# A change to a kernel

A Trainium2 kernel in raw Bass. Each change is traced through the code before it is run; then its result is given, and at the end why.

## The inputs

From the reference program:

~~~python
D_MODEL = 1024
BATCH = 1
SEQ = 512
DEPTH = 2
N_A_LAYERS = DEPTH // 2
N_B_LAYERS = DEPTH - N_A_LAYERS
HEAD_DIM = 64
ROPE_DIMS = HEAD_DIM // 4
ROPE_THETA = 500000.0
NORM_EPS = 1e-5
Q_BLOCK = 128
DIFF_HEADS = 6
DIFF_V_DIM = 2 * HEAD_DIM
DIFF_QK_WIDTH = DIFF_HEADS * 2 * HEAD_DIM
DIFF_V_WIDTH = DIFF_HEADS * DIFF_V_DIM
MEM_TOKENS = 256
MEM_HEADS = 4
MEM_Q_WIDTH = MEM_HEADS * HEAD_DIM
DIL_GROUPS = ((128, 1), (512, 4), (2048, 16))
DIL_HEADS = 12
DIL_BLOCK = 128
DIL_QK_WIDTH = len(DIL_GROUPS) * DIL_HEADS * HEAD_DIM
A_IN_WIDTH = 2 * DIFF_QK_WIDTH + DIFF_V_WIDTH + MEM_Q_WIDTH
B_IN_WIDTH = DIL_QK_WIDTH + MEM_Q_WIDTH
MIX_OUT_WIDTH = DIFF_V_WIDTH + MEM_Q_WIDTH
PEER_HEADS = 8
PEER_N_KEYS = 128
PEER_N_EXPERTS = PEER_N_KEYS ** 2
PEER_TOPK = 16
PEER_QUERY_DIM = 256
PEER_HALF = PEER_QUERY_DIM // 2
PEER_CHUNK = 128
kernel_name = "hybrid_diffattn_dilated_peer_yoco"
_drawn_inputs = setup_inputs
def setup_inputs(seed: int = 0) -> dict:
    key = jax.random.key(seed)
    ks = jax.random.split(key, 18)
    f32 = jnp.float32
    def nrm(k, shape, scale):
        return jax.random.normal(k, shape, f32) * scale
    def gain(k, shape):
        return 1.0 + 0.02 * jax.random.normal(k, shape, f32)
    D = D_MODEL
    return {
        "x": nrm(ks[0], (BATCH, SEQ, D), 1.0),
        "mem": nrm(ks[1], (BATCH, MEM_TOKENS, D), 1.0),
        "norm_mix": gain(ks[2], (DEPTH, D)),
        "a_w_in": nrm(ks[3], (N_A_LAYERS, D, A_IN_WIDTH), D ** -0.5),
        "a_lambda": nrm(ks[4], (N_A_LAYERS, 4, HEAD_DIM), 0.1),
        "a_subln": gain(ks[5], (N_A_LAYERS, DIFF_V_DIM)),
        "b_w_in": nrm(ks[6], (N_B_LAYERS, D, B_IN_WIDTH), D ** -0.5),
        "norm_mem": gain(ks[7], (DEPTH, D)),
        "w_mem_kv": nrm(ks[8], (DEPTH, D, 2 * MEM_Q_WIDTH), D ** -0.5),
        "w_out": nrm(ks[9], (DEPTH, MIX_OUT_WIDTH, D), MIX_OUT_WIDTH ** -0.5),
        "norm_ffn": gain(ks[10], (DEPTH, D)),
        "peer_wq": nrm(ks[11], (DEPTH, D, PEER_HEADS * PEER_QUERY_DIM), D ** -0.5),
        "peer_keys": nrm(ks[12], (DEPTH, PEER_HEADS, 2, PEER_N_KEYS, PEER_HALF), PEER_HALF ** -0.5),
        "peer_u": nrm(ks[13], (DEPTH, PEER_N_EXPERTS, D), D ** -0.5),
        "peer_v": nrm(ks[14], (DEPTH, PEER_N_EXPERTS, D), PEER_TOPK ** -0.5),
        "shared_norm": gain(ks[15], (D,)),
        "shared_w_kv": nrm(ks[16], (D, 2 * DIL_QK_WIDTH), D ** -0.5),
        "final_norm": gain(ks[17], (D,)),
    }
def setup_inputs(seed=0):
    import zlib
    import numpy as np
    out = dict(_drawn_inputs(seed))
    spreads = {}
    factors = {'a_lambda': 3.219,
     'norm_mem': 7.605,
     'shared_norm': 7.251,
     'final_norm': 8.28,
     'a_subln': 2.968,
     'norm_ffn': 2.975}
    for name, (base, spread) in spreads.items():
        noise = np.random.default_rng([zlib.crc32(name.encode()), seed]).standard_normal(out[name].shape)
        drawn = base * np.exp(spread * noise) if base else spread * noise
        out[name] = jnp.asarray(drawn.astype(out[name].dtype))
    for name, factor in factors.items():
        out[name] = (out[name] * factor).astype(out[name].dtype)
    return out
~~~

## The kernel

This version passes the check below. Parts that the changes do not touch are left out, as marked.

~~~python
import itertools
import math
from contextlib import ExitStack
import numpy as np
import concourse.bass as bass
from concourse import mybir
F32 = mybir.dt.float32
F32R = mybir.dt.float32r
BF16 = mybir.dt.bfloat16
F16 = mybir.dt.float16
U32 = mybir.dt.uint32
ALU = mybir.AluOpType
# ... lines 13 to 15 left out
P = 128
D = 1024
S = 512
M = 256
HD = 64
KC = D // P
TT = S // P
MT = M // P
# ... lines 24 to 27 left out
MEM_HEADS = 4
DIL_HEADS = 12
DIL = 4
# ... lines 31 to 57 left out
G_MIX0, G_MIX1, G_MEM0, G_MEM1, G_FFN0, G_FFN1, G_SHARED = range(7)
# ... lines 59 to 85 left out
class Stage:
# ... lines 87 to 90 left out
    def ps(self, name, shape, dt=F32):
        return self.ctx.enter_context(self.nc.psum_tensor(f"{self.name}_{name}", shape, dt))
    def sem(self, name):
        self.sems.append(self.nc.alloc_semaphore(f"{self.name}_{name}"))
# ... lines 95 to 108 left out
def value_stage(nc, name, before, w_dram, gain, n_chunks, cw, h, n_near, out, raw, next_w):
    tiles = TT
    block = Program()
    st = Stage(nc, name)
    with st.ctx:
        far_h = [st.sb("far0", [P, KC, S], F32R, side="right")]
        w = [st.sb("w0", [P, 2, KC, cw], F32R, side="right"), st.sb("w1", [P, 2, KC, cw], F32R)]
        far_h.append(st.sb("far1", [P, KC, S], F32R))
        bank = st.ps("bank", [P, 4, 512])
# ... lines 118 to 145 left out
        def product(pe, c, t):
# ... lines 147 to 152 left out
            for k in range(KC):
# ... lines 154 to 157 left out
                for s, (a, b) in enumerate(((0, hi(c)), (0, lo(c)), (1, hi(c)))):
                    mm = pe.matmul(bank[:, n % 4, 0:cw], (h if c < n_near else far_h)[a][:, k, t * P:(t + 1) * P],
# ... lines 160 to 178 left out
        def _(act):
            for c in range(1, n_chunks):
# ... lines 181 to 184 left out
                if c == 1:
                    act.wait_ge(before.x_lo_ready, 2 * TT)
                    for k in range(KC):
                        for to, fr in zip(far_h, h):
                            act.activation(to[:, k, :].rearrange("p (r j) -> p r j", r=DIL),
# ... lines 190 to 198 left out
        def _(dve):
            for c in range(n_chunks):
                for t in range(tiles):
# ... lines 202 to 205 left out
                    dve.wait_ge(summed, n + 1)
                    dve.tensor_copy(out(t, c), bank[:, n % 4, 0:cw]).then_inc(moved, 1)
    block.sems, block.load_first, block.upper, block.lower = st.sems, load_first, upper, lower
    block.first_product = lambda pe: product(pe, 0, 0)
# ... lines 210 to 218 stand in the diff
    DIL_END = EARLY + UP * PAIRS
    UNITS = DIL_END + EARLY
    DENSE = EARLY + UP * (PAIRS - 1)
    LATE = DENSE + UP + 1
    W = HD + 2
    h_hi, h_lo = h
    cos, sin = rope
# ... lines 226 to 232 stand in the diff
        return (n - EARLY) // UP, (n - EARLY) % UP
    def near_from(n):
        return P if is_dil(n) and place(n)[1] == 0 else 0
    def mem_place(n):
        u = n if n < EARLY else n - DIL_END + EARLY
        return u // 2, 2 * (u % 2)
    block = Program()
    st = Stage(nc, name)
    with st.ctx:
# ... lines 242 to 244 left out
        q_memT = st.sb("q_memT", [P, MT, S])
# ... lines 246 to 250 left out
        bias = st.sb("bias", [P, 3, 2, 2])
        rec = st.sb("rec", [P, 2, 2])
        mem_stat = st.sb("mem_stat", [P, 2 * EARLY, 2, 2, 2])
        oT = st.sb("oT", [P, 2, P])
# ... lines 255 to 262 stand in the diff
         t_moved, valued, copied, returned, inverted, o_moved, near_stored, near_loaded, shifted, cexped, combined, own,
         mem_k_loaded, mem_v_loaded) = [
            st.sem(s) for s in ("hi_ready", "lo_ready", "summed", "bank_free", "shuffled", "sin_ready", "rot_done",
                                "scored", "maxed", "biased", "exped", "turned", "t_moved", "valued", "copied",
                                "returned", "inverted", "o_moved", "near_stored", "near_loaded", "shifted", "cexped", "combined", "own",
                                "mem_k_loaded", "mem_v_loaded")]
        def score_banks(n):
            t = bank if n >= DENSE and (n - DENSE) % 2 else s_ps
            return t[:, :, :].rearrange("p h (a k) -> p h a k", a=2) if t is bank else t[:, :, :, :]
        def e_at(n):
            if n >= DENSE and (n - DENSE) % 3 == 2:
                return kq[:, (PAIRS - 2) % 2, 0:2, :].rearrange("p h (a k) -> p h a k", a=2)
            return e[:, (n - DENSE) % 3 if n >= DENSE else n % 2, :, :, :]
        def turned_for(n):
            return n - 1 if n < DENSE + 2 else n - 2
        def stat_at(n, what):
# ... lines 279 to 281 left out
            return mem_stat[:, n if n < EARLY else n - DIL_END + EARLY, :, :, what]
        @block.keep("sync")
        def _(sp):
            def load(m):
                sp.dma_start(w[:, m % 2, :, :], w_dram[m]).then_inc(w_loaded[m % 2], 16)
            def store_near(i):
                sp.wait_ge(o_moved, EARLY + UP * (i + 1))
                sp.dma_start(mix_dram[i].rearrange("(t p) c -> p t c", p=P),
                             both[:, i % 2, 0, :, :, :].rearrange("p t h c -> p t (h c)")).then_inc(near_stored, 16)
            def load_near(i):
                sp.wait_ge(near_stored, 16 * (i + 1))
                if i:
                    sp.wait_ge(combined, i)
                sp.dma_start(near[:, :, :, :].rearrange("p r h c -> p r (h c)"),
                             mix_dram[i].rearrange("(j r) c -> j r c", r=DIL)).then_inc(near_loaded, 16)
            sp.dma_start(mem_kT[:, :, :], mem_dram[:, 0, :, :]).then_inc(mem_k_loaded, 16)
            sp.dma_start(mem_v[:, :, :], mem_dram[:, 1, :, :]).then_inc(mem_v_loaded, 16)
# ... lines 299 to 308 stand in the diff
                if n == AHEAD:
                    sp.wait_ge(lo_ready, KSTEPS)
                sp.dma_start(raw[:, n, :], next_w[n]).then_inc(next_loaded[n], 16)
            store_near(PAIRS - 2)
            load_near(PAIRS - 2)
            store_near(PAIRS - 1)
        @block.keep("tensor")
        def _(pe, follow):
# ... lines 317 to 326 stand in the diff
            def scores(n):
# ... lines 328 to 334 stand in the diff
                    pe.wait_ge(exped, last + 1)
                if is_dil(n):
                    i, r = place(n)
                    if r == 0:
                        pe.wait_ge(rot_done, 6 * (i + 1))
                    first = near_from(n)
                    for hh in range(2):
                        rows = slice(hh * HD, (hh + 1) * HD)
                        pe.matmul(into[:, hh, 0, first:HALF], kq[rows, i % 2, 3, r * P:(r + 1) * P],
                                  kq[rows, i % 2, 0, (r - 1) * P + first:(r + 1) * P], start=True, stop=True,
                                  skip_group_check=True)
                    for g in (1, 2):
                        for hh in range(2):
                            rows = slice(hh * HD, (hh + 1) * HD)
                            mm = pe.matmul(into[:, hh, 1, (g - 1) * P:g * P], kq[rows, i % 2, 3 + g, r * P:(r + 1) * P],
                                           kq[rows, i % 2, g, r * P:(r + 1) * P], start=True, stop=True,
                                           skip_group_check=True)
                else:
                    hp, t = mem_place(n)
# ... lines 354 to 359 stand in the diff
                            mm = pe.matmul(into[:, hh, a, :], q_memT[rows, hp, (t + a) * P:(t + a + 1) * P],
                                           mem_kT[rows, hp, :], start=True, stop=True, skip_group_check=True)
                mm.then_inc(scored, 1)
            def output(n):
# ... lines 364 to 369 left out
                for a in range(2):
                    for b in range(alone if a == 0 else 0, 2):
                        for hh in range(2):
                            if is_dil(n):
                                i, r = place(n)
                                hv = ((a + a * b) * DIL_HEADS + 2 * i + hh) * HD
# ... lines 376 to 379 left out
                            mm = pe.matmul(oT_ps[hh * HD:(hh + 1) * HD, a, :], vv,
# ... lines 381 to 384 left out
            def turn_back(n):
# ... lines 386 to 388 left out
                for a in range(2):
                    mm = pe.transpose(o_ps[:, a, :], oT[:, a, :], ident[:, :])
# ... lines 391 to 400 left out
            for K in range(LEAD * KC):
                product(K)
            for s in range(UNITS + 3):
                for K in range(first_step(s), first_step(s + 1)):
                    product(K)
                if 0 <= s - 2 < UNITS:
                    output(s - 2)
                if s < DENSE:
                    scores(s)
                if 0 <= s - 3 < UNITS - 1:
                    turn_back(s - 3)
                if DENSE < s < UNITS - 1:
                    scores(s + 1)
                if 0 <= s - 1 < UNITS:
                    turn(s - 1)
                if s == DENSE:
                    scores(s)
                    scores(s + 1)
                if s >= UNITS - 1:
                    if s - UNITS + 1 < TURNED:
                        follow.turn_o(pe, s - UNITS + 1)
        @block.keep("scalar")
        def _(act, follow):
            def upper(K):
                m, k = K // KC, K % KC
# ... lines 426 to 438 left out
            def copy_output(n):
# ... lines 440 to 442 left out
                act.activation(oT[:, :, :], oT_ps[:, 0:2, :], ACT.Copy).then_inc(copied, 1)
# ... lines 444 to 460 left out
            for K in range(LEAD * KC):
                upper(K + KC)
            for s in range(UNITS + 3):
                if DENSE + 1 < s and s - 1 < UNITS:
                    exps(s - 1)
                if 0 <= s - 3 < UNITS:
                    copy_output(s - 3)
                if 0 <= s - 2 < UNITS:
                    move_turned(s - 2)
                if s in (UNITS, UNITS + 1):
                    follow.upper_w(act, s - UNITS)
                    follow.upper_o(act, s - UNITS)
                if 0 <= s - 1 < UNITS and s <= DENSE + 1:
                    exps(s - 1)
                for K in range(first_step(s), first_step(s + 1)):
                    if K + KC < KSTEPS:
                        upper(K + KC)
                if s >= 9 and (s - 9) % UP == 0 and (s - 9) // UP < PAIRS - 2:
                    combine((s - 9) // UP)
                if s == LATE:
                    combine(PAIRS - 2)
        @block.keep("vector")
        def _(dve, follow):
            step = Steps(dve, own)
            def lower(K):
                m, k = K // KC, K % KC
                dve.wait_ge(hi_ready, K + 1)
                dve.scalar_tensor_tensor(out=w_lo[:, m % 2, k, :], in0=w[:, m % 2, k, :], scalar=gain(m, k),
                                         in1=w_hi[:, m % 2, k, :].bitcast(F32), op0=ALU.mult,
# ... lines 490 to 496 stand in the diff
                    dve.wait_ge(rot_done, m - LEAD)
                dve.stream_shuffle(tsin[:, :], bank[:, m % 2, :], PARTNER).then_inc(shuffled, 1)
                dve.tensor_tensor(tcos[:, :], bank[:, m % 2, :], cos[:, :], ALU.mult).then_inc(bank_free, 1)
            def sines(m):
                dve.wait_ge(shuffled, m - LEAD + 1)
                dve.tensor_tensor(tsin[:, :], tsin[:, :], sin[:, :], ALU.mult).then_inc(sin_ready, 1)
            def rotate(m):
                dve.wait_ge(sin_ready, m - LEAD + 1)
                dve.wait_ge(bank_free, m + 1)
                i, slot = (m - LEAD) // 6, (m - LEAD) % 6
                if slot % 3 == 0:
                    to, crossed, straight = kq[:, i % 2, slot, :], tsin[:, :], tcos[:, :]
                else:
                    to = kq[:, i % 2, slot, :].rearrange("p (r j) -> p r j", r=DIL)
                    crossed, straight = [z[:, :].rearrange("p (j r) -> p r j", r=DIL) for z in (tsin, tcos)]
                dve.tensor_tensor(to, crossed, straight, ALU.add).then_inc(rot_done, 1)
# ... lines 513 to 533 left out
            def finish(n):
# ... lines 535 to 539 left out
                if is_dil(n):
                    i, r = place(n)
                    to = both[:, i % 2, :, r, :, 0:HD]
                else:
                    hp, t = mem_place(n)
                    to = o[:, t:t + 2, D - M + hp * P:D - M + (hp + 1) * P].rearrange("p a (h c) -> p a h c", c=HD)
                dve.tensor_tensor(to, o_ps[:, 0:2, :].rearrange("p a (h c) -> p a h c", c=HD),
                                  rec[:, :, :].unsqueeze(3).broadcast_to([P, 2, 2, HD]),
                                  ALU.mult).then_inc(o_moved, 1)
            def shift(i):
                far = both[:, i % 2, 1, :, :, :]
                dve.wait_ge(near_loaded, 16 * (i + 1))
                dve.wait_ge(o_moved, EARLY + UP * (i + 1))
# ... lines 553 to 576 left out
            def rope_turn(K):
                m = K // KC - 1
                if K % KC == 0 and 0 <= m < LEAD:
                    plain(m)
                if K % KC == 0 and m >= LEAD:
                    halves(m)
                if K % KC == 2 and m >= LEAD:
                    sines(m)
                if K % KC == 4 and m >= LEAD:
                    rotate(m)
            for K in range(KC):
                lower(K)
            for K in range(LEAD * KC):
                rope_turn(K)
                lower(K + KC)
            for s in range(UNITS + 4):
                if s in (UNITS + 2, UNITS + 3):
                    dve.wait_ge(turned, UNITS)
# ... lines 595 to 601 stand in the diff
                    finish(s - 4)
# ... lines 603 to 622 stand in the diff
                    combine_far((s - 10) // UP)
                if s == LATE:
                    shift(PAIRS - 2)
                if s == LATE + 1:
                    combine_near(PAIRS - 2)
                    combine_far(PAIRS - 2)
            dve.wait_ge(combined, PAIRS - 1)
            dve.wait_ge(o_moved, UNITS)
        def turn_last(pe):
            pe.wait_ge(copied, UNITS)
            pe.wait_ge(o_moved, UNITS - 1)
            for a in range(2):
                mm = pe.transpose(o_ps[:, a, :], oT[:, a, :], ident[:, :])
            mm.then_inc(returned, 1)
    def o_ready(pe, f):
        if f < PAIRS - 1:
            pe.wait_ge(combined, f + 1)
        elif f >= PAIRS:
            pe.wait_ge(o_moved, EARLY if f == PAIRS else UNITS)
    block.sems, block.o_ready, block.next_loaded, block.late = st.sems, o_ready, next_loaded, turn_last
    block.banks_free = lambda pe: pe.wait_ge(o_moved, UNITS)
    block.near_stored, block.near_free = (near_stored, 16 * PAIRS), (combined, PAIRS - 1)
    return block
def front_stage(nc, a, consts, x, gains, rstd, h, mem0, mem_dram, raw, next_w, split, warm):
# ... lines 647 to 661 left out
    with Stage(nc, "front") as st:
        memx = st.sb("memx", [P, MT, D])
        junk = st.sb("junk", [P, 2, D])
        ssq = st.sb("ssq", [P, MT + TT])
        mrstd = st.sb("mrstd", [P, MT])
        diag = st.sb("diag", [P, MT + TT, P])
        mem = [[st.sb(f"mem{layer}_{n}", [P, KC, M], F32R) for n in range(2)] for layer in range(2)]
        w = [st.sb(f"w{n}", [P, RW, PIECE], F32R) for n in range(2)]
        mem1 = st.sb("mem1", [P, 2, MT, M])
        dots = st.sb("dots", [P, 2])
        t_ps = st.ps("t_ps", [P, 4, 512])
        bank = st.ps("bank", [P, 4, 512])
        mem_loaded = [st.sem(f"mem_loaded{t}") for t in range(MT)]
# ... lines 675 to 694 left out
        with nc.Block() as block:
            @block.sync
            def _(sp):
# ... lines 698 to 702 left out
                for t in range(MT):
# ... lines 704 to 712 left out
                for (to, fr), sem in zip(loads, loaded):
                    sp.dma_start(to, fr).then_inc(sem, 16)
# ... lines 715 to 732 left out
            def _(pe):
                def turn_mem(f):
                    if f >= 4:
                        pe.wait_ge(mem_lo_ready[0], f - 3)
                    for t in range(MT):
# ... lines 738 to 742 left out
                def turn_x(f):
# ... lines 744 to 748 left out
                    for t in range(TT):
                        if f == 0:
                            pe.wait_ge(diag_ready, MT + t + 1)
                        mm = pe.matmul(t_ps[:, f % 4, t * P:(t + 1) * P], x[:, t, f * P:(f + 1) * P],
                                       diag[:, MT + t, :], start=True, stop=True)
                    mm.then_inc(x_turned, 1)
                def keys(layer, k):
                    pe.wait_ge(mem_lo_ready[layer], k + 1)
                    for m in range(MT):
# ... lines 758 to 763 left out
                        for s, (u, b) in enumerate(((0, 0), (1, 0), (0, 1))):
                            mm = pe.matmul(bank[:, n % 4, 0:M], w[u][:, q % RW, k * P:(k + 1) * P],
# ... lines 766 to 769 left out
                def values(layer, t):
# ... lines 771 to 773 left out
                    for k in range(KC):
# ... lines 775 to 777 left out
                        for s, (u, b) in enumerate(((0, 0), (1, 0), (0, 1))):
                            mm = pe.matmul(bank[:, n % 4, 0:M], mem[layer][b][:, k, t * P:(t + 1) * P],
# ... lines 780 to 783 left out
                for layer, turn in enumerate((turn_mem, turn_x)):
# ... lines 785 to 790 left out
                    for t in range(MT):
                        values(layer, t)
            @block.scalar
            def _(act):
# ... lines 795 to 808 left out
                def square(t):
                    act.wait_ge(x_loaded[t], 16)
                    if t == 1:
                        act.wait_ge(mem_squared, MT)
                    else:
                        act.wait_ge(x_squared_act, 1)
                    act.activation(junk[:, 1, :], x[:, t, :], ACT.Square,
                                   accum_out=ssq[:, MT + t:MT + t + 1]).then_inc(x_squared_act, 1)
# ... lines 817 to 824 left out
                act.activation(ssq[:, 0:MT], ssq[:, 0:MT], ACT.Sqrt).then_inc(mem_rooted, 1)
# ... lines 826 to 844 left out
                act.activation(ssq[:, MT:MT + TT], ssq[:, MT:MT + TT], ACT.Sqrt).then_inc(x_rooted, 1)
# ... lines 846 to 857 left out
                for (to, fr), n in zip(narrowed[2:], (5, 0)):
                    act.wait_ge(loaded[n], 16)
                    act.activation(to, fr, ACT.Copy)
# ... lines 861 to 863 left out
            def _(dve):
# ... lines 865 to 872 left out
                def square(t):
# ... lines 874 to 876 left out
                    dve.tensor_tensor_reduce(junk[:, 0, :], x[:, t, :], x[:, t, :], 1.0, 0.0, ALU.mult, ALU.add,
                                             ssq[:, MT + t:MT + t + 1]).then_inc(x_squared_dve, 1)
# ... lines 879 to 882 left out
                def take(n):
                    layer, kind, t = n // 4, n // 2 % 2, n % 2
                    to = mem0[kind][:, t, :] if layer else mem1[:, kind, t, :]
                    dve.wait_ge(summed, n + 1)
                    dve.tensor_copy(to, bank[:, n % 4, 0:M]).then_inc(taken, 1)
# ... lines 888 to 891 left out
                dve.wait_ge(mem_squared, MT)
                dve.tensor_scalar(ssq[:, 0:MT], ssq[:, 0:MT], 1.0 / D, EPS, ALU.mult, ALU.add).then_inc(mem_meaned, 1)
                dve.wait_ge(mem_rooted, 1)
                dve.reciprocal(mrstd[:, :], ssq[:, 0:MT]).then_inc(inverted, 1)
                dve.wait_ge(inverted, 1)
                dve.wait_ge(ident_loaded, 16)
                for m in range(MT):
# ... lines 899 to 915 left out
                dve.tensor_scalar(ssq[:, MT:MT + TT], ssq[:, MT:MT + TT], 1.0 / D, EPS, ALU.mult,
# ... lines 917 to 921 left out
                dve.reciprocal(rstd[:, :], ssq[:, MT:MT + TT]).then_inc(inverted, 1)
                dve.wait_ge(inverted, 2)
                for t in range(TT):
                    dve.tensor_scalar(diag[:, MT + t, :], ident[:, :], rstd[:, t:t + 1], None,
# ... lines 926 to 944 left out
                for to, fr in narrowed[:2]:
                    dve.tensor_copy(to, fr)
# ... lines 947 to 956 left out
def first_mix_stage(nc, name, ident, ident_b, causal, h, w_feat, w_tok, rope, mem, o, neg_lam, subln, raw, next_w, ss, split, warm):
    NA = DIFF_HEADS
    CW = NA * P // 2
    HALF = 2 * P
    LEAD = MT
    QMEM = 2 * NA
    ITEMS = [("mem", 0), ("mem", 1), ("q", 0), ("k", 0), ("v", 0, 0), ("q", 1), ("v", 0, 1), ("k", 1), ("v", 0, 2),
             ("v", 0, 3), ("q", 2), ("k", 2), ("q", 3), ("v", 1, 0), ("k", 3), ("v", 1, 1), ("q", 4), ("k", 4),
             ("v", 1, 2), ("v", 1, 3), ("q", 5), ("k", 5)]
    KSTEPS = len(ITEMS) * KC
# ... lines 967 to 974 left out
    UNITS = [("mem", u) for u in range(MEM_HEADS)] + [("diff", hd, t) for hd in range(NA) for t in range(TT)]
    NUNITS = len(UNITS)
    last_unit = {hd: max(n for n, u in enumerate(UNITS) if u[:2] == ("diff", hd)) for hd in range(NA)}
    QUOTA = [5, 5, 5, 6, 6, 7, 7, 7, 9, 7, 7, 8, 9, 6, 6, 6, 7, 5, 6, 6, 7, 6, 6, 5, 6]
    LAST = len(QUOTA) - 1
# ... lines 980 to 982 left out
    def first_step(s):
        return LEAD * KC + sum(QUOTA[:s])
    def is_diff(n):
        return UNITS[n][0] == "diff"
    def blocks(n):
        return UNITS[n][2] + 1 if is_diff(n) else 8
    def mem_place(n):
        u = UNITS[n][1]
# ... lines 991 to 996 left out
    st = Stage(nc, name)
    with st.ctx:
# ... lines 999 to 1004 left out
        q_memT = st.sb("q_memT", [P, MT, S])
# ... lines 1006 to 1011 left out
        bank = st.ps("bank", [P, 2, 512])
        s_ps = st.ps("s_ps", [P, 2, 512])
        t_ps = st.ps("t_ps", [P, 2, 512])
        o_ps = st.ps("o_ps", [P, 2, 512])
        w_loaded = [st.sem(f"w_loaded{u}") for u in range(2)]
        next_loaded = [st.sem(f"next_loaded{n}") for n in range(NR)]
        (v_loaded, hi_ready, lo_ready, summed, bank_free, shuffled, sin_ready, rot_done, scored, maxed, biased, exped,
         mixed, turned, t_moved, valued, inverted, o_moved, squared, meaned, rooted, normed, own) = [st.sem(s) for s in (
             "v_loaded", "hi_ready", "lo_ready", "summed", "bank_free", "shuffled", "sin_ready", "rot_done", "scored",
             "maxed", "biased", "exped", "mixed", "turned", "t_moved", "valued", "inverted", "o_moved", "squared",
             "meaned", "rooted", "normed", "own")]
        def rope_count(hd, which):
            return 2 * hd + which
# ... lines 1025 to 1033 left out
        def score_banks(n):
            return bank if n >= LAST and (n - LAST) % 2 else s_ps
# ... lines 1036 to 1054 left out
        def _(pe, follow):
            def product(K):
                i, k = K // KC, K % KC
                what = ITEMS[i]
                if k == 0 and i >= 2:
                    pe.wait_ge(bank_free, i - 1)
                if what[0] == "v":
# ... lines 1062 to 1065 left out
                    for s, (a, b) in enumerate(((h_hi, wv_hi), (h_hi, wv_lo), (h_lo, wv_hi))):
                        mm = pe.matmul(bank[:, i % 2, 0:CW], a[:, k, at], b[:, k, :],
                                       start=(k == 0 and s == 0), stop=(k == KC - 1 and s == 2))
                else:
# ... lines 1070 to 1072 left out
                    for s, (a, b) in enumerate(((w_hi, h_hi), (w_lo, h_hi), (w_hi, h_lo))):
                        mm = pe.matmul(bank[:, i % 2, :], a[:, q % 2, k, :], b[:, k, :],
# ... lines 1075 to 1077 left out
            def scores(n):
                into = score_banks(n)
                if n == LAST + 1:
                    pe.wait_ge(bank_free, len(ITEMS))
                elif n:
                    pe.wait_ge(exped, n - 1 if n > LAST else n)
                if is_diff(n):
                    _, hd, t = UNITS[n]
                    if t == 0:
                        pe.wait_ge(rot_done, 2 * (hd + 1))
                    for p in range(2):
                        pe.matmul(into[:, p, t * P:(t + 1) * P], ident_b[:, :], causal[:, :], start=True, stop=False,
                                  skip_group_check=True)
                    for p in range(2):
                        rows = slice(p * HD, (p + 1) * HD)
                        mm = pe.matmul(into[:, p, 0:(t + 1) * P], kq[rows, hd % 2, 0, t * P:(t + 1) * P],
                                       kq[rows, hd % 2, 1, 0:(t + 1) * P], start=False, stop=True,
                                       skip_group_check=True)
                else:
                    hp, t = mem_place(n)
                    if n == 0:
                        pe.wait_ge(bank_free, LEAD)
                    for a in range(2):
                        for hh in range(2):
                            rows = slice(hh * HD, (hh + 1) * HD)
                            mm = pe.matmul(into[:, hh, a * HALF:(a + 1) * HALF],
                                           q_memT[rows, hp, (t + a) * P:(t + a + 1) * P],
                                           mem_kT[rows, hp, :], start=True, stop=True, skip_group_check=True)
                mm.then_inc(scored, 1)
            def turn(n):
# ... lines 1108 to 1114 left out
                for b in range(blocks(n)):
# ... lines 1116 to 1119 left out
                    to = t_ps[:, n % 2 if is_diff(n) else b // 4, b % 4 * P:(b % 4 + 1) * P]
                    mm = pe.transpose(to, fr, ident[:, :])
                mm.then_inc(turned, 1)
            def output(n):
# ... lines 1124 to 1126 left out
                if is_diff(n):
                    _, hd, t = UNITS[n]
                    pe.wait_ge(bank_free, item_of[("v", hd // 3, t)] + 1)
                    for b in range(t + 1):
                        mm = pe.matmul(o_ps[:, n % 2, 0:P], eT[:, n % 2, b * P:(b + 1) * P],
                                       v[:, b, hd * P:(hd + 1) * P], start=b == 0, stop=b == t)
                else:
                    hp = mem_place(n)[0]
                    for a in range(2):
                        for hh in range(2):
                            for b in range(2):
                                at = (4 * hh + 2 * a + b) * P
                                mm = pe.matmul(o_ps[:, n % 2, (2 * a + hh) * P:(2 * a + hh) * P + HD],
# ... lines 1140 to 1143 left out
            for K in range(LEAD * KC):
                product(K)
            for s in range(NUNITS + 3):
                if s <= LAST:
                    for K in range(first_step(s), first_step(s + 1)):
                        product(K)
                if LAST < s < NUNITS:
                    scores(s)
# ... lines 1152 to 1157 left out
                if s < LAST:
                    scores(s)
                if 0 <= s - 2 < NUNITS and s <= ENDING:
                    turn(s - 2)
                if s == LAST:
                    scores(s)
        @block.keep("scalar")
        def _(act, follow):
# ... lines 1166 to 1206 left out
            for i in range(LEAD):
                for p in PREP_AT.get(i, ()):
                    prepare(p)
            for s in range(NUNITS + 3):
# ... lines 1211 to 1218 left out
                if s <= LAST:
# ... lines 1220 to 1223 left out
                if s == LAST:
# ... lines 1225 to 1232 left out
        def _(dve, follow):
# ... lines 1234 to 1259 left out
            def finish(n):
                dve.wait_ge(valued, n + 1)
                dve.wait_ge(inverted, n + 1)
                if is_diff(n):
                    _, hd, t = UNITS[n]
                    to = o[:, t, hd * P:(hd + 1) * P]
                    dve.tensor_scalar(to, o_ps[:, n % 2, 0:P], stat[:, n, 0, 0:1], None, ALU.mult).then_inc(o_moved, 1)
                    dve.wait_ge(o_moved, n + 1)
                    dve.tensor_tensor_reduce(junk[:, :], to, to, 1.0, 0.0, ALU.mult, ALU.add,
                                             ss[:, hd, t:t + 1]).then_inc(squared, 1)
                else:
                    hp, t = mem_place(n)
                    wide = [P, 2, 2, HD]
                    to = o[:, t:t + 2, D - M + hp * P:D - M + (hp + 1) * P].rearrange("p a (h c) -> p a h c", c=HD)
                    fr = o_ps[:, n % 2, :].rearrange("p (a h c) -> p a h c", a=2, c=P)[:, :, :, 0:HD]
                    by = stat[:, n, 0, :].rearrange("p (a h) -> p a h", a=2).unsqueeze(3).broadcast_to(wide)
                    dve.tensor_tensor(to, fr, by, ALU.mult).then_inc(o_moved, 1)
# ... lines 1277 to 1280 left out
            def normalise():
# ... lines 1282 to 1284 left out
                for hd in range(EARLY_HEADS):
                    for t in range(TT):
                        to = o[:, t, hd * P:(hd + 1) * P]
                        ins = dve.tensor_scalar(to, to, ss[:, hd, t:t + 1], None, ALU.mult)
# ... lines 1289 to 1291 left out
            def crossed(i):
# ... lines 1293 to 1296 left out
                dve.stream_shuffle(tsin[:, :], bank[:, i % 2, :], PARTNER).then_inc(shuffled, 1)
                dve.tensor_tensor(tcos[:, :], bank[:, i % 2, :], cos[:, :], ALU.mult).then_inc(bank_free, 1)
            def sines(i):
                n = turned_tiles().index(ITEMS[i])
                dve.wait_ge(shuffled, n + 1)
                dve.tensor_tensor(tsin[:, :], tsin[:, :], sin[:, :], ALU.mult).then_inc(sin_ready, 1)
            def rotate(i):
                what, hd = ITEMS[i]
                dve.wait_ge(sin_ready, turned_tiles().index(ITEMS[i]) + 1)
                dve.wait_ge(bank_free, i + 1)
                if hd >= 2:
                    dve.wait_ge(scored, last_unit[hd - 2] + 1)
                dve.tensor_tensor(kq[:, hd % 2, 0 if what == "q" else 1, :], tsin[:, :], tcos[:, :],
                                  ALU.add).then_inc(rot_done, 1)
            def plain(i):
                what = ITEMS[i]
                dve.wait_ge(summed, i + 1)
                if what[0] == "v":
                    c, t = what[1:]
                    to, fr = v[:, t, c * CW:(c + 1) * CW], bank[:, i % 2, 0:CW]
                else:
                    to, fr = q_memT[:, what[1], :], bank[:, i % 2, :]
                dve.tensor_copy(to, fr).then_inc(bank_free, 1)
# ... lines 1320 to 1334 left out
            def after_item(K):
# ... lines 1336 to 1340 left out
                if ITEMS[i][0] in "qk":
                    if K % KC == 0:
                        crossed(i)
                    if K % KC == 2:
                        sines(i)
                    if K % KC == 4:
                        rotate(i)
                elif K % KC == 0:
                    plain(i)
            for K in range(LEAD * KC):
                after_item(K)
            for s in range(NUNITS + 4):
# ... lines 1353 to 1356 left out
                if s == LAST + 2:
                    follow.lower_w(dve, 0)
                if LAST <= s - 2 < NUNITS:
# ... lines 1360 to 1362 left out
                if s <= LAST:
                    for K in range(first_step(s), first_step(s + 1)):
                        after_item(K)
                if s == LAST:
                    for K in range(KSTEPS, KSTEPS + KC):
                        after_item(K)
                if 0 <= s - 1 < LAST:
# ... lines 1370 to 1380 left out
    def o_ready(pe, f):
        if f < EARLY_HEADS:
            pe.wait_ge(normed, 1)
        elif f >= NA:
            pe.wait_ge(o_moved, UNITS.index(("mem", MEM_HEADS - 1)) + 1)
# ... lines 1386 to 1389 left out
def out_stage(nc, name, mixing, rows, ident, w_dram, q_dram, o, strided, o_gain, x_gain, x, rstd, h, ring, ss, merge, mix_dram, warm):
# ... lines 1391 to 1401 left out
    st = Stage(nc, name)
    with st.ctx:
# ... lines 1404 to 1409 left out
        bank = st.ps("bank", [P, 2, 2, 512])
# ... lines 1411 to 1572 left out
        def _(dve):
# ... lines 1574 to 1577 left out
            def head_normalise(hd):
# ... lines 1579 to 1581 left out
                for t in range(TT):
                    to = o[:, t, hd * P:(hd + 1) * P]
# ... lines 1584 to 1614 left out
            def add(t):
                for c in range(2):
                    dve.wait_ge(summed, 2 * t + c + 1)
                    to = x[:, t, half(c)]
                    dve.tensor_tensor(to, bank[:, t % 2, c, :], to, ALU.add).then_inc(added, 1)
# ... lines 1620 to 1678 left out
TD = TT - 1
SD = TD * P
NTD = SD // TB
def peer_stage(nc, name, before, ident, iota16, iota2, h, ring, src, x, rstd, rows_of, drams, warm, final=None, after=None):
# ... lines 1683 to 1692 left out
    HK = HEADS * TOPK
    HALF = D // 2
    PAIRS = HK
# ... lines 1696 to 1745 left out
    st = Stage(nc, name)
    with st.ctx:
# ... lines 1748 to 1752 left out
        with Stage(nc, name + "r") as early:
# ... lines 1754 to 1787 left out
            t_ps = early.ps("t_ps", [P, 512])
# ... lines 1789 to 1796 left out
        bank = st.ps("bank", [P, TD, 2, 512])
        turn_ps = st.ps("turn_ps", [P, 2, 512])
# ... lines 1799 to 1841 left out
        def _(sp):
# ... lines 1843 to 1872 left out
            for n in range(BLOCKS + 1):
# ... lines 1874 to 1887 left out
                if n == SUM0 + 1 and after is not None:
                    sp.wait_ge(used, 2 * PAIRS)
# ... lines 1890 to 1892 left out
                if n == FRONT + 40 and final is not None:
                    sp.wait_ge(used, PAIRS)
# ... lines 1895 to 1904 left out
        def _(pool):
# ... lines 1906 to 1909 left out
            def fetch(g):
# ... lines 1911 to 1915 left out
                table = u_rows if g < PAIRS else v_rows
                at = g % PAIRS
# ... lines 1918 to 1926 left out
        def _(pe):
# ... lines 1928 to 1953 left out
            def scores(hp):
                pe.wait_ge(taken, hp + 1)
                if hp == 0:
                    pe.wait_ge(keys_loaded, 16)
                if hp >= 2:
                    pe.wait_ge(listed, hp - 1)
                for t in range(TT):
                    mm = pe.matmul(s_ps[:, hp % 2, t, :], qT[:, hp % 2, t * P:(t + 1) * P], keysT[:, hp, :],
                                   start=True, stop=True)
                mm.then_inc(scored, 1)
# ... lines 1964 to 1983 left out
            def values(n):
# ... lines 1985 to 1989 left out
                for t in range(TD):
                    if j == 0 and t == TD - 1:
                        pe.wait_ge(taken, FRONT)
                    for s, (w, v) in enumerate(((w_hi, hi), (w_hi, lo), (w_lo, hi))):
                        for half in range(2):
                            mm = pe.matmul(bank[:, t, half, :], w[:, c % 2, b, t * P:(t + 1) * P],
# ... lines 1996 to 1999 left out
            for n in range(FRONT):
                product(n, 0)
                if 1 <= n <= NQ:
                    scores(n - 1)
# ... lines 2004 to 2009 left out
            def last_values(t, c, n):
# ... lines 2011 to 2013 left out
                for s, (w, v) in enumerate(((w_hi, hi), (w_hi, lo), (w_lo, hi))):
                    mm = pe.matmul(bank[:, t, c, :], w[:, j // CH % 2, j % CH, tokens(t)], v[:, n % NH, half(c)],
# ... lines 2016 to 2166 left out
        def _(dve):
# ... lines 2168 to 2171 left out
            def first_lists(hp):
                dve.wait_ge(scored, hp + 1)
                scores = s_ps[:, hp % 2, :, :]
                for t in range(TT):
                    step.mark(dve.max(best[:, t, hp, 0:8], scores[:, t, :]))
                settled()
                for t in range(TT):
                    step.mark(dve.max_index(best_at[:, t, hp, 0:8], best[:, t, hp, 0:8], scores[:, t, :]))
                    ins = dve.match_replace(rest[:, t, :], best[:, t, hp, 0:8], scores[:, t, :], LOWEST)
# ... lines 2181 to 2307 left out
            def use_row(g):
                row, at = grow[:, g % RG, :], g % PAIRS
                dve.wait_ge(gathered[g % RG], 16 * (g // RG + 1))
                if g < PAIRS:
# ... lines 2312 to 2341 left out
            def add_rows(a):
                if a == 0:
                    dve.wait_ge(x_loaded, 16)
                    dve.wait_ge(used, 2 * PAIRS)
# ... lines 2346 to 2348 left out
            def add_halves(t):
                for c in range(2):
                    dve.wait_ge(halves_done, 2 * (t - 1) + c + 1)
                    to = x[:, t, half(c)]
                    dve.tensor_tensor(to, bank[:, t - 1, c, :], to, ALU.add).then_inc(added, 1)
                    if final is not None:
# ... lines 2355 to 2358 left out
                        dve.tensor_tensor(acc[:, t % 2, half(c)], to, xrow[:, half(c)], ALU.mult).then_inc(gained, 1)
# ... lines 2360 to 2382 left out
            def lower_x(t):
                for b in range(2):
                    dve.wait_ge(x_hi_ready, 2 * t + b + 1)
                    to = slice(4 * b, 4 * b + 4)
                    dve.tensor_tensor(x_lo[:, to, tokens(t)], turn_ps[:, b, :].rearrange("p (f j) -> p f j", j=P),
                                      x_hi[:, to, tokens(t)].bitcast(F32), ALU.subtract).then_inc(x_lo_ready, 1)
# ... lines 2389 to 2480 left out
def trunk(nc, a, out):
    with ExitStack() as ctx:
# ... lines 2483 to 2503 left out
        mix_dram = nc.dram_tensor("near", (DIL_HEADS // 2, S, 2 * (HD + 2)), F32).ap()
        mem_dram = nc.dram_tensor("mem_kv", (P, 2, MT, M), F32).ap()
        def peer_ring(st, side=None):
# ... lines 2507 to 2512 left out
        def peer(layer, ring, before, final=None, after=None):
# ... lines 2514 to 2518 left out
        with Stage(nc, "layer0") as st:
            mem0 = [st.sb(name, [P, MT, M]) for name in ("mem_kT", "mem_v")]
# ... lines 2521 to 2544 left out
        with Stage(nc, "layer1") as st:
            mem = (st.sb("mem_kT", [P, MT, M], side="right"), st.sb("mem_v", [P, MT, M], side="right"))
            NT = 3 * DIL_HEADS * HD // P
# ... lines 2548 to 2551 left out
            with Stage(nc, "dil") as st2:
                v = st2.sb("v", [P, TT, NT * P])
                shared.append(value_stage(nc, "sv", experts, a["w_shared_v"], lambda k: gains[:, G_SHARED, k:k + 1], 6,
                                          SVW, h, 2, lambda t, c: v[:, t, c * 384:(c + 1) * 384], raw, a["w_b_mix"]))
# ... lines 2556 to 2562 stand in the diff
            peer_st = Stage(nc, "peer1")
            ring = peer_ring(peer_st)
            before = mix_out(1, mixing1, o, True, lambda f: None, ring, merge=merge)
        layer_block(nc, mixing1, before, peer(1, ring, before, (a["final"].broadcast_to([P, D]), out)))
# ... lines 2567 to 2591 left out
def layouts(inp):
    def feat(w):
        return w.reshape(KC, P, w.shape[1] // P, P).transpose(2, 1, 0, 3)
    def tok(w, cw):
        return w.reshape(KC, P, w.shape[1] // cw, cw).transpose(2, 1, 0, 3)
    def col(g):
        return g.reshape(KC, P).transpose(1, 0)
# ... lines 2599 to 2608 stand in the diff
                                                      ("norm_mem", 1), ("norm_ffn", 0), ("norm_ffn", 1))]
                          + [col(inp["shared_norm"])], axis=1),
        "subln": inp["a_subln"][0].reshape(P, 1), "lam": inp["a_lambda"].reshape(1, 4 * HD),
        "final": inp["final_norm"].reshape(1, D),
        "w_a_feat": feat(np.concatenate([a_w[:, 0:2 * dq], a_w[:, 3 * dq:]], axis=1)),
        "w_a_tok": tok(a_w[:, 2 * dq:3 * dq], 384),
        "w_b_mix": feat(np.concatenate(mix, axis=1)), "w_shared_v": tok(kv[:, nd:], 384),
# ... lines 2616 to 2638 left out
~~~

## The check

Each version is built for the chip and then run in the instruction-level simulator with its race detector on. The run must end, and the outputs must be finite and agree with the reference within bounds. A version can fail by a data race, a semaphore race, a deadlock, NaN or inf, wrong values, a read of memory that it has not written, or a refusal by the build. The simulator fills memory that was never written with NaN and refuses most reads of bytes that still belong to an earlier tile.

## Change 1, to the kernel above

~~~diff
--- before.py
+++ after.py
@@ -210,9 +210,10 @@
     return block
 def dilated_stage(nc, name, ident, ident_b, masks, h, w_dram, gain, rope, v, mem, mem_dram, o, mix_dram, raw, next_w, merge):
     HALF = 2 * P
-    LEAD = MT
+    LEAD = MT // 2
     PAIRS = DIL_HEADS // 2
-    TILES = LEAD + 6 * PAIRS
+    TURNED_TILES = LEAD + 6 * PAIRS
+    TILES = TURNED_TILES + MT - LEAD
     KSTEPS = TILES * KC
     EARLY = 2
     UP = DIL
@@ -226,7 +227,9 @@
     mem_kT, mem_v = mem
     both, near, peak, below, share, total = merge
     def first_step(s):
-        return LEAD * KC + 24 * min(s, EARLY) + 12 * max(0, min(s, DENSE) - EARLY)
+        if s > DENSE:
+            return min(KSTEPS, TURNED_TILES * KC + 3 * (s - DENSE))
+        return LEAD * KC + 24 * min(s, EARLY) + 12 * max(0, s - EARLY)
     def is_dil(n):
         return EARLY <= n < DIL_END
     def place(n):
@@ -255,8 +258,9 @@
         bank = st.ps("bank", [P, 2, 512])
         s_ps = st.ps("s_ps", [P, 2, 2, HALF])
         t_ps = st.ps("t_ps", [P, 2, 512])
-        oT_ps = st.ps("oT_ps", [P, 4, P])
-        o_ps = st.ps("o_ps", [P, 4, P])
+        out_ps = st.ps("out_ps", [P, 4, P])
+        oT_ps, o_ps = out_ps[:, 0:2, :], out_ps[:, 2:4, :]
+        late_ps = st.ps("late_ps", [P, 512])
         w_loaded = [st.sem(f"w_loaded{u}") for u in range(2)]
         next_loaded = [st.sem(f"next_loaded{n}") for n in range(NR)]
         (hi_ready, lo_ready, summed, bank_free, shuffled, sin_ready, rot_done, scored, maxed, biased, exped, turned,
@@ -299,10 +303,10 @@
             for m in range(2, TILES):
                 sp.wait_ge(lo_ready, (m - 1) * KC)
                 load(m)
+                if m >= 18 and (m - 18) % 6 == 0 and m + 2 < TILES:
+                    store_near((m - 18) // 6)
                 if m >= 19 and (m - 19) % 6 == 0 and m + 1 < TILES:
-                    store_near((m - 19) // 6)
-                if m >= 20 and (m - 20) % 6 == 0:
-                    load_near((m - 20) // 6)
+                    load_near((m - 19) // 6)
             store_near(PAIRS - 3)
             load_near(PAIRS - 3)
             for n in range(NR):
@@ -317,10 +321,11 @@
             def product(K):
                 m, k = K // KC, K % KC
                 pe.wait_ge(lo_ready, K + 1)
-                if k == 0 and m >= 2:
+                if k == 0 and 2 <= m < TURNED_TILES:
                     pe.wait_ge(bank_free, m - 1)
+                to = bank[:, m % 2, :] if m < TURNED_TILES else late_ps[:, :]
                 for s, (a, b) in enumerate(((w_hi, h_hi), (w_lo, h_hi), (w_hi, h_lo))):
-                    mm = pe.matmul(bank[:, m % 2, :], a[:, m % 2, k, :], b[:, k, :],
+                    mm = pe.matmul(to, a[:, m % 2, k, :], b[:, k, :],
                                    start=(k == 0 and s == 0), stop=(k == KC - 1 and s == 2))
                 if k == KC - 1:
                     mm.then_inc(summed, 1)
@@ -328,7 +333,7 @@
                 into = score_banks(n)
                 last = n - 2 if n > DENSE else n - 1
                 if n == DENSE + 1:
-                    pe.wait_ge(bank_free, TILES)
+                    pe.wait_ge(bank_free, TURNED_TILES)
                 elif n and is_dil(last):
                     pe.wait_ge(maxed, last + 1)
                 elif n:
@@ -354,6 +359,8 @@
                     if n == 0:
                         pe.wait_ge(bank_free, LEAD)
                         pe.wait_ge(mem_k_loaded, 16)
+                    if n == DIL_END:
+                        pe.wait_ge(bank_free, TILES)
                     for a in range(2):
                         for hh in range(2):
                             rows = slice(hh * HD, (hh + 1) * HD)
@@ -490,7 +497,10 @@
                                          op1=ALU.subtract).then_inc(lo_ready, 1)
             def plain(m):
                 dve.wait_ge(summed, m + 1)
-                dve.tensor_copy(q_memT[:, m, :], bank[:, m % 2, :]).then_inc(bank_free, 1)
+                if m < LEAD:
+                    dve.tensor_copy(q_memT[:, m, :], bank[:, m % 2, :]).then_inc(bank_free, 1)
+                else:
+                    dve.tensor_copy(q_memT[:, LEAD, :], late_ps[:, :]).then_inc(bank_free, 1)
             def halves(m):
                 dve.wait_ge(summed, m + 1)
                 if m > LEAD:
@@ -595,7 +605,7 @@
                     follow.lower_w(dve, s - UNITS - 2)
                     follow.lower_o(dve, s - UNITS - 2)
                 if s == DENSE:
-                    halves(TILES - 1)
+                    halves(TURNED_TILES - 1)
                 if 0 <= s - 1 < DENSE:
                     maximum(s - 1)
                 if 0 <= s - 4 < UNITS:
@@ -603,20 +613,23 @@
                 if s >= 10 and (s - 10) % UP == 0 and (s - 10) // UP < PAIRS - 3:
                     combine_near((s - 10) // UP)
                 for K in range(first_step(s), first_step(s + 1)):
-                    if K == KSTEPS - KC:
+                    if K == (TURNED_TILES - 1) * KC:
                         shift(PAIRS - 3)
-                    rope_turn(K)
+                    if K < TURNED_TILES * KC:
+                        rope_turn(K)
                     if K + KC < KSTEPS:
                         lower(K + KC)
                 if s == DENSE - 1:
                     combine_near(PAIRS - 3)
                     combine_far(PAIRS - 3)
                 if s == DENSE:
-                    sines(TILES - 1)
-                    rotate(TILES - 1)
+                    sines(TURNED_TILES - 1)
+                    rotate(TURNED_TILES - 1)
                     maximum(s)
                 if DENSE < s + 1 < UNITS:
                     maximum(s + 1)
+                if s == DENSE + 2:
+                    plain(TILES - 1)
                 if s >= 9 and (s - 9) % UP == 0 and (s - 9) // UP < PAIRS - 3:
                     shift((s - 9) // UP)
                 if s >= 10 and (s - 10) % UP == 0 and (s - 10) // UP < PAIRS - 3:
@@ -2556,7 +2569,7 @@
                 layer_block(nc, mixing0, before, experts, shared[0])
                 o = st.sb("o", [P, TT, D], side="right")
                 def gain(m, k):
-                    which = G_SHARED if m >= MT and (m - MT) % 6 < 3 else G_MIX1
+                    which = G_SHARED if 1 <= m <= NT * 2 and (m - 1) % 6 < 3 else G_MIX1
                     return gains[:, which, k:k + 1]
                 mixing1 = dilated_stage(nc, "ba", ident, ident_b, masks, h, a["w_b_mix"], gain, (cos, sin), v, mem, mem_dram, o,
                               mix_dram, raw, first_rows(1), merge)
@@ -2599,10 +2612,11 @@
     a_w, b_w, kv = inp["a_w_in"][0], inp["b_w_in"][0], inp["shared_w_kv"]
     dq = DIFF_HEADS * P
     nd = 3 * DIL_HEADS * HD
-    mix = [b_w[:, nd:]]
+    mix = [b_w[:, nd:nd + P]]
     for i in range(DIL_HEADS // 2):
         at = [(g * DIL_HEADS + 2 * i) * HD for g in range(3)]
         mix += [kv[:, c:c + P] for c in at] + [b_w[:, c:c + P] for c in at]
+    mix.append(b_w[:, nd + P:])
     r = {
         "x": inp["x"], "mem": inp["mem"],
         "gains": np.stack([col(inp[n][l]) for n, l in (("norm_mix", 0), ("norm_mix", 1), ("norm_mem", 0),
~~~

### Trace

1. Hunks in order.
- Constants: `LEAD = MT // 2` is 1, `TURNED_TILES` is 37, `TILES` stays 38, `KSTEPS` 304. EARLY 2, UP 4, DIL_END 26, UNITS 28, DENSE 22 and LATE 27 are unchanged.
- `first_step` gets a tail beyond DENSE.
- PSUM: `oT_ps` and `o_ps` become halves of one `out_ps`; `late_ps` is new.
- Sync: `store_near`/`load_near` move one tile earlier.
- PE: the last tile goes to `late_ps`; waits on `bank_free` use 37, and 38 before unit 26.
- DVE: `plain` for the late tile, the guard on `rope_turn`, `plain(TILES - 1)` at s = 24.
- `gain` and the weight layout are reordered to match.

2. Step schedule. first_step(0) = 8, (1) = 32, (2) = 56, (10) = 152, (21) = 284, (22) = 296, (23) = min(304, 299) = 299, (24) = 302, (25) = 304, then flat. Thus K 0..7 is the lead loop, 284..295 runs at s = 21, 296..298 at 22, 299..301 at 23 and 302..303 at 24. Every K is issued once. `lower(K + KC)` reaches 303 at K = 295 in s = 21, so the late products find `lo_ready` at 304 without needing later DVE work.

3. Weight order and gain. Tile 0 is `b_w[:, nd:nd + P]`, tiles 1..36 are six pairs of three kv and three b columns, and tile 37 is `b_w[:, nd + P:]`, which is 128 columns wide. `gain` with NT = 18 tests 1 <= m <= 36 and (m-1) % 6 < 3: m = 1..3 shared, 4..6 mix, 34..36 mix, 37 mix. The order agrees.

4. Does `bank_free` still count right? `plain(0)` gives 1, `halves(1..36)` give 37, `plain(37)` gives 38. `scores(0)` waits for 1, which covers q_memT row 0, and mem_place(0), (1) use hp 0. `plain(0)` is reached at K = 8, since rope_turn has m = 0 there. Product m = 2 waits for 1 and m = 36 for 35. `scores(23)`, the first to use `bank`, waits for 37; `halves(36)` opens DVE's s = 22. The late tile never touches `bank`.

5. Late tile. PE issues K = 303 at s = 24 and raises `summed` to 38. DVE's `plain(37)` at s = 24 waits for 38 and copies `late_ps` to row LEAD = 1. `scores(26)` goes out at PE s = 25 and waits for `bank_free` 38. mem_place(26) has u = 2, hp = 1, and that row is now written. Can this cycle? `maximum(25)` precedes `plain(37)` on DVE at s = 24 and needs `scores(25)`, issued by PE at s = 24, before the blocked unit 26. It closes by those positions.

6. Rope and kq. Pair i occupies m = 1+6i..6+6i, and both m and first_step drop by one tile together, so the rotations keep their place among the units. `rotate(36)` gives `rot_done` 36, which `scores(22)` needs with i = 5; it comes in DVE s = 22 and PE asks for it in s = 22 after its products. DVE reaches it without needing unit 22.

7. Sync queue. Stores run at m = 18, 24, 30 (36 fails 38 < 38) and loads at 19, 25, 31. At m = 18 `store_near(0)` waits for `o_moved` 6, i.e. `finish(5)` at DVE s = 9, before that step's K loop. Could DVE need tile 19 sooner? lower(152) comes at K = 144, inside s = 9 after `finish(5)`. No cycle there. The last store in the loop pair, `store_near(3)`, needs `finish(17)` at s = 21, and `shift(3)` at K = 288 lies in the s = 21 loop afterwards. The order holds.

8. PSUM space: bank 2, s_ps 2, t_ps 2, out_ps 4·128·4 = 2048 bytes = 1, late_ps 1, total 8 banks. It fits exactly. `late_ps` is written only by PE and read only by DVE after `summed`.

9. The new sharing is `oT_ps, o_ps = out_ps[:, 0:2, :], out_ps[:, 2:4, :]`. Before, each tensor was padded to a whole 2 KiB bank with only 0:2 used. Three engines now meet in one bank: PE writes oT_ps in `output` and o_ps in `turn_back`, ACT reads oT_ps in `copy_output`, and DVE reads o_ps in `finish`. All use all four quadrants. The Trainium skill's PSUM page states that two engines in one bank and quadrant at once collide even at disjoint columns, reads against reads included, and that guarding must be by bank.

10. Are those accesses ordered? For a middle trip take s = 13. PE issues `output(11)`, then `turn_back(10)`. ACT issues `copy_output(10)`, then `move_turned(11)`. DVE issues `finish(9)`. `finish(9)` reads o_ps columns after `turn_back(9)`, which PE issued at s = 12. PE's next write to the shared bank is `output(11)`, before `turn_back(10)`. By the visible pattern of `turn_last` (`copied` UNITS, `o_moved` UNITS - 1), `turn_back(10)` would wait for `o_moved` 10, but it stands after `output(11)` on PE.

11. Could another chain hold `output(11)` behind `finish(9)`? Its input is the turned block moved by `move_turned(11)`, which comes from `turn(11)` at PE s = 12, exps(11) and `maximum(11)` on DVE s = 12. DVE does `finish(8)` in that same step after `maximum(11)`, and `finish(9)` a step later. So DVE work that `output(11)` depends on precedes `finish(9)`; nothing in that chain follows it. The printed products add no such edge, since `lo_ready` runs a tile ahead.

12. ACT against DVE: `copy_output(10)` reads columns 0:2 after `output(10)`; `finish(9)` reads columns 2:4 after `turn_back(9)`. On PE both predecessors lie in s = 12, and neither reader's printed lines refer to the other. Two engines may read the bank together.

13. The guards of `output`, `turn_back`, `copy_output` and part of `finish` are left out (lines 364 to 369, 386 to 388, 440 to 442, 535 to 539). The diff alters none of them, so they are guards belonging to two separate banks. An `o_moved` wait in `output` would have had no purpose there, though it cannot be excluded from the print.

14. Does sharing also harm values through start flags? `output(n)` finishes its accumulation on PE before `turn_back(n - 1)` is issued, and a transpose overwrites. The start of one clears bits only, and no group stays open across the other. Values survive; only concurrency is at issue.

15. Operands: slices of an access pattern index as before, at most 512 columns per matmul. No refusal appears.

16. Weighing: schedule, counts, layout and near transfers close. What stays open is the merged bank, where `output(n + 1)` and `copy_output(n)` have no printed order against `finish(n - 1)`. The forecast is a PSUM bank conflict reported by the race detector, with the unseen guards as the remaining doubt.

Verdict before the run: it fails with a data race (chance of passing: 24 in 100).

### Result

The version failed with a data race.

~~~text
PsumBankConflict: PSUM bank conflict (core 0): DVE READ(ba_out_ps) and the earlier Activation READ(ba_out_ps) both use PSUM bank 6, partitions 0-31, and nothing orders them: the earlier instruction is Activation instruction #1392 and engine DVE is only synchronized with Activation instructions through #1391.
Prior Instruction I-30830 : ACT Activation wait:S[ba_returned]>=1 out=[dt.float32@ba_oT_set:[[256, 128], [1, 256]]] in=[dt.float32@ba_out_ps_set:[[512, 128], [1, 256]], 0, 1, 0] func=ActivationFunctionType.Copy  update:S[ba_copied]++1
Current Instruction I-33947 : DVE TensorTensor wait:S[ba_inverted]>=1 out=[dt.float32@layer1_o_set+768:[[4096, 128], [1024, 2], [1, 128]]] in=[dt.float32@ba_out_ps_set+256:[[512, 128], [1, 256]], dt.float32@ba_rec_set:[[4, 128], [1, 4], [0, 64]]] op=AluOpType.mult  update:S[ba_o_moved]++1
~~~

## Trying a fix

Step 12 found it: ACT's `ba_returned` >= 1 copy, instruction #1392, and DVE's `ba_inverted` >= 1 `finish` read share bank 6; DVE knows #1391. Repair: separate `oT_ps`/`o_ps` banks. `late_ps` makes nine, so tile 37 takes `bank`; serialising readers would stall against single-buffered `oT`.

~~~diff
--- before.py
+++ after.py
@@ -228,7 +228,5 @@
     both, near, peak, below, share, total = merge
     def first_step(s):
-        if s > DENSE:
-            return min(KSTEPS, TURNED_TILES * KC + 3 * (s - DENSE))
-        return LEAD * KC + 24 * min(s, EARLY) + 12 * max(0, s - EARLY)
+        return min(KSTEPS, LEAD * KC + 24 * min(s, EARLY) + 12 * max(0, s - EARLY))
     def is_dil(n):
         return EARLY <= n < DIL_END
@@ -259,7 +257,6 @@
         s_ps = st.ps("s_ps", [P, 2, 2, HALF])
         t_ps = st.ps("t_ps", [P, 2, 512])
-        out_ps = st.ps("out_ps", [P, 4, P])
-        oT_ps, o_ps = out_ps[:, 0:2, :], out_ps[:, 2:4, :]
-        late_ps = st.ps("late_ps", [P, 512])
+        oT_ps = st.ps("oT_ps", [P, 4, P])
+        o_ps = st.ps("o_ps", [P, 4, P])
         w_loaded = [st.sem(f"w_loaded{u}") for u in range(2)]
         next_loaded = [st.sem(f"next_loaded{n}") for n in range(NR)]
@@ -322,7 +319,7 @@
                 m, k = K // KC, K % KC
                 pe.wait_ge(lo_ready, K + 1)
-                if k == 0 and 2 <= m < TURNED_TILES:
+                if k == 0 and m >= 2:
                     pe.wait_ge(bank_free, m - 1)
-                to = bank[:, m % 2, :] if m < TURNED_TILES else late_ps[:, :]
+                to = bank[:, m % 2, :]
                 for s, (a, b) in enumerate(((w_hi, h_hi), (w_lo, h_hi), (w_hi, h_lo))):
                     mm = pe.matmul(to, a[:, m % 2, k, :], b[:, k, :],
@@ -334,5 +331,5 @@
                 last = n - 2 if n > DENSE else n - 1
                 if n == DENSE + 1:
-                    pe.wait_ge(bank_free, TURNED_TILES)
+                    pe.wait_ge(bank_free, TILES)
                 elif n and is_dil(last):
                     pe.wait_ge(maxed, last + 1)
@@ -501,5 +498,5 @@
                     dve.tensor_copy(q_memT[:, m, :], bank[:, m % 2, :]).then_inc(bank_free, 1)
                 else:
-                    dve.tensor_copy(q_memT[:, LEAD, :], late_ps[:, :]).then_inc(bank_free, 1)
+                    dve.tensor_copy(q_memT[:, LEAD, :], bank[:, m % 2, :]).then_inc(bank_free, 1)
             def halves(m):
                 dve.wait_ge(summed, m + 1)
@@ -626,9 +623,8 @@
                     sines(TURNED_TILES - 1)
                     rotate(TURNED_TILES - 1)
+                    plain(TILES - 1)
                     maximum(s)
                 if DENSE < s + 1 < UNITS:
                     maximum(s + 1)
-                if s == DENSE + 2:
-                    plain(TILES - 1)
                 if s >= 9 and (s - 9) % UP == 0 and (s - 9) // UP < PAIRS - 3:
                     shift((s - 9) // UP)
~~~

Separate tensors restore the bank split the unseen guards were written for, and PSUM totals eight banks. Products 296..303 run at s = 22; tile 37 waits for `bank_free` 36, and `scores(23)` for 38. `plain(37)` precedes `maximum(22)` on DVE, so no cycle shows. `LEAD` stays 1 and the second memory tile stays last. The main doubt is the near transfers, moved one tile earlier, whose faults the first message may have hidden. Chance of passing: 84 in 100.

The patched version passed the check.

The run confirms that with separate output banks and the late tile in `bank` the version passes; it was not run on a chip. The patch cures the fault and gives up the spread of tile 37 over s = 22 to 24 and its own bank: `scores(23)` now waits for it. The try's "would stall" was never run and leans on left-out guards. No hunk was tested alone. The wait at `DIL_END` is now redundant.

## Why change 1 failed

The deciding rule, from the message and the PSUM page alike, is that two engines are kept apart by bank and quadrant, reads included; different columns do not help. In the original kernel `oT_ps` and `o_ps` were separate tensors of 2 KiB, so the same two unordered reads met in different banks.

On a chip. A run could go wrong too: the page measures ScalarE reads against VectorE reads at disjoint columns raising `PSUM_COLLISION`, mostly with wrong data. This kernel on a chip was not run.

The trace in hindsight. The forecast before the first run was right, by the right cause: step 9 found the merged bank and step 12 decided it. Step 7 is false in "The last store in the loop pair, `store_near(3)`": the loop's last store is `store_near(2)` at m = 30, and `store_near(3)` follows the loop; its waits were still counted correctly. Steps 10, 11 and 13 leaned on left-out guards. The first result settles that those guards do not order the two reads. Step 11 is also false in "The printed products add no such edge". At s = 13 PE issues products 188 to 199 before `output(11)`, and `product(199)` waits for `lower(199)`, which DVE issues at K = 191 of its own s = 13, after `finish(9)`. A middle step has twelve products while `lo_ready` runs only eight ahead, so from s = 4 to s = 21 the printed code does put `output(n + 1)` behind `finish(n - 1)`, and step 16 was wrong to leave that pair open there. In the failing version no `lower` remains from s = 22 on to order that pair. The runs do not settle it: the first check stopped at the read pair, and in the patched version the two sides use different banks.

To carry over. When two PSUM tensors are merged into one bank to save space, check each pair of accesses by two engines to that bank that share a quadrant for an order, reads against reads included, because waits written for separate banks need not supply one.
